# A change to a kernel

A Trainium2 kernel in raw Bass. Each change is traced through the code before it is run; then its result is given, and at the end why.

## The inputs

From the reference program:

~~~python
D_MODEL = 1024
BATCH = 1
SEQ = 512
DEPTH = 1
N_META = 16
HEAD_DIM = 64
SWA_Q_HEADS = D_MODEL // (2 * HEAD_DIM)
SWA_KV_HEADS = max(SWA_Q_HEADS // 4, 1)
SWA_GROUP = SWA_Q_HEADS // SWA_KV_HEADS
FOX_HEADS = D_MODEL // (2 * HEAD_DIM)
SWA_Q_W = SWA_Q_HEADS * HEAD_DIM
SWA_KV_W = SWA_KV_HEADS * HEAD_DIM
FOX_W = FOX_HEADS * HEAD_DIM
D_MIX = SWA_Q_W + FOX_W
OFF_QA = SWA_Q_W
OFF_KA = OFF_QA + SWA_KV_W
OFF_VA = OFF_KA + SWA_KV_W
OFF_QB = OFF_VA + FOX_W
OFF_KB = OFF_QB + FOX_W
OFF_VB = OFF_KB + FOX_W
D_PROJ = OFF_VB + FOX_HEADS
WINDOW = 128
BLOCK = 128
N_BUCKETS = 32
MAX_DISTANCE = 128
D_FF = -(-8 * D_MODEL // (3 * 256)) * 256
EPS = 1e-6
NEG_INF = -1e30
DEPTH_2 = 2
CONF_WIDTH = 512
CONF_KERNEL = 31
SC_WIDTH = 512
SC_KERNEL = 3
MLA_HEADS = 8
QK_NOPE = 64
QK_ROPE = 32
V_HEAD = 64
Q_LORA = 384
KV_LORA = 256
MLA_WIDTH = MLA_HEADS * V_HEAD
ROPE_THETA = 10000.0
Q_BLOCK = 128
N_BRANCH = 3
LN_EPS = 1e-5
RMS_EPS = 1e-6
ADA_SCALE = 0.5
def setup_inputs(seed=0):
    out = dict(first_inputs(seed))
    for name, value in second_inputs(seed + 1).items():
        if name != "x":
            out[name + "_2"] = value
    return out
def setup_inputs(seed=0):
    import zlib
    import numpy as np
    out = dict(_drawn_inputs(seed))
    spreads = {}
    factors = {'sinks': 8.0,
     'b_ada_2': 4.742,
     'conv_a_w_2': 3.335,
     'conv_a_b_2': 8.0,
     'ln_a_g_2': 8.0,
     'ln_a_b_2': 8.0,
     'w_a_out_2': 3.112,
     'q_norm_g_2': 8.0,
     'kv_norm_g_2': 8.0,
     'w_uq_2': 8.0,
     'w_ukv_2': 5.327,
     'w_c_out_2': 5.282}
    for name, (base, spread) in spreads.items():
        noise = np.random.default_rng([zlib.crc32(name.encode()), seed]).standard_normal(out[name].shape)
        drawn = base * np.exp(spread * noise) if base else spread * noise
        out[name] = __import__('jax').numpy.asarray(drawn.astype(out[name].dtype))
    for name, factor in factors.items():
        out[name] = (out[name] * factor).astype(out[name].dtype)
    return out
~~~

## The kernel

This version passes the check below. Parts that the changes do not touch are left out, as marked.

~~~python
import math
from contextlib import ExitStack
import numpy as np
import concourse.bass as bass
from concourse import mybir
ALU = mybir.AluOpType
ACT = mybir.ActivationFunctionType
AX = mybir.AxisListType
F32 = mybir.dt.float32
F32R = mybir.dt.float32r
I32 = mybir.dt.int32
P = 128
T = 512
NM = 16
D = 1024
KD = D // P
DH = 64
HEADS = 8
# ... lines 19 to 72 left out
        self.eng.wait_ge(self.sem, self.base + mark)
    def link(self, ins):
        self.need(self.mark(ins))
TF1, TF2 = 3 + NB + 1 + 3 + 6 + 6 + KF + KD - 1, 66
FILL1 = (5 + 3 + 4 + 4 + KF + 1, 4 + 3 + 4 + 4 + KF + 1)
FILL2 = 55
EARLY = KD // 2
SQ1, SQ2 = 4 * KD, 5 + 2 * KC + EARLY + KD
SPREADS1 = 4
SQUARES2 = 5 + KC + KD
NORM1, NORM2 = 4, 6
SP1, SP2 = 2 * KD, KD + 5 + 3 * KC + KD
OWN1, OWN2 = 134, 196
BATCHES = 2 * HEADS * 2
FOX_BATCHES = BATCHES // 2
# ... lines 88 to 96 stand in the diff
        t = i // KD
        return t, i % KD, KD, S_Q2 + t // 2, t % 2
    t = (i - n1) // 4
    return Q2_TILES + QA_TILES + t, (i - n1) % 4, 4, S_OF + t // 4, t % 4
def tiles_ended(j):
    return [dense_step(i)[0] for i in range(dense_until(j - 1), dense_until(j))
            if dense_step(i)[1] == dense_step(i)[2] - 1]
SPLITS = {j0 + k: (g, k) for j0, g in ((2, 8), (9, 9), (15, 10), (22, 11), (27, 12)) for k in range(4)}
def batch_head(j):
    return 2 * (j // 4) + j % 2
def batch_blocks(j):
    first = j // 2 % 2 == 0
    if j < FOX_BATCHES:
        return (0, 3) if first else (1, 2)
    return (0, 1) if first else (2, 3)
def batch_keys(j, b):
    return NM + P * (b + 1 if j < FOX_BATCHES else min(b, 1) + 1)
def batch_columns(j):
    first, second = batch_blocks(j)
    n1, n2 = batch_keys(j, first), batch_keys(j, second)
    c2 = T - NM if j < FOX_BATCHES and second == 3 else T
    return ((first, n1, 0, 0), (second, n2, c2, n1))
def batch_turned(j):
    first, second = batch_blocks(j)
    if j >= FOX_BATCHES:
# ... lines 122 to 125 left out
def program(nc, a, out):
    ctx = ExitStack()
    with ctx:
        base = (nc.sbuf_base + 31) // 32 * 32
        at = [base]
        def sb_at(name, shape, dt, offset):
            assert offset + 4 * int(np.prod(shape[1:])) <= nc.sbuf_usable_end // 32 * 32, name
            return nc.alloc_sbuf_tensor_at(name, shape, dt, offset=offset)
        def sb(name, shape, dt=F32, offset=None):
            if offset is not None:
                at[0] = offset
            t = sb_at(name, shape, dt, at[0])
            at[0] += (4 * int(np.prod(shape[1:])) + 31) // 32 * 32
            return t
# ... lines 140 to 144 left out
        Xh = sb_at("Xh", [P, KD, T], F32R, o_xh)
        o_xl = at[0]
        Xl1 = sb("Xl1", [P, KD, NM + T], F32R)
        Xf1 = sb_at("Xf1", [P, KD, NM + T], F32, o_xl)
        Xl = sb_at("Xl", [P, KD, T], F32R, o_xl)
        Xf = sb_at("Xf", [P, KD, T], F32, o_xl)
        o_wlo = at[0]
        w_raw = sb("w_raw", [P, NBUF, SLOT])
        w_lo = sb_at("w_lo", [P, NBUF, SLOT], F32R, o_wlo)
# ... lines 154 to 163 left out
        pos = sb_at("pos", [P, T], I32, at[0])
# ... lines 165 to 190 left out
        Qa = sb("Qa", [P, 4, T])
        o_kb = at[0]
        Kb = sb("Kb", [P, HEADS, NM + T])
        o_ka = at[0]
        at[0] += 4 * (NM + T)
        V = sb("V", [P, NB, 640])
        Vm = sb("Vm", [P, 640])
        y1 = sb_at("y1", [P, KD, T], F32, o_qb)
        o_fox = [in_phase(o_kb + 8 * (NM + T) * i) for i in range(4)]
        assert all(o + 8 * T <= o_kb + 8 * (NM + T) * (i + 1) for i, o in enumerate(o_fox))
        fox_h = [sb_at(f"fox_h{i}", [P, T], F32R, o_fox[i]) for i in range(4)]
        fox_l = [sb_at(f"fox_l{i}", [P, T], F32R, o_fox[i] + 4 * T) for i in range(4)]
# ... lines 203 to 210 left out
        PTm = sb("PTm", [P, 2, 2 * P], offset=o_p + 15040)
        o_end = at[0]
        brow = sb_at("brow", [P, HEADS, ROW], F32, o_qb)
        assert 4 * HEADS * ROW <= 4 * (HEADS + 4) * T
        tabb_hi = sb("tabb_hi", [33, HEADS, P], F32R, offset=o_p)
        o_hot = at[0]
        onehot = sb("onehot", [33, ROW])
        onehot_r = sb_at("onehot_r", [33, ROW], F32R, o_hot)
        tabb_lo = sb("tabb_lo", [33, HEADS, P], F32R)
        assert at[0] <= o_end
        cum_tri = sb("cum_tri", [P, NM + T], offset=o_end)
        metaT = sb("metaT", [P, KD, NM])
        sqm = sb("sqm", [P, KD, NM])
        accm = sb("accm", [P, NM])
        Rm = sb("Rm", [P, NM])
        wf = sb("wf", [P, KD, 8])
        wf_hi = sb("wf_hi", [P, KD, 8], F32R)
        wf_lo = sb("wf_lo", [P, KD, 8], F32R)
# ... lines 229 to 235 stand in the diff
        y = sb("y", [P, KD, T])
        act_h = sb("act_h", [P, 4, T], F32R)
        act_l = sb("act_l", [P, 4, T], F32R)
        ada_w = sb("ada_w", [P, 2, D])
        cact = sb("cact", [P, D])
        sgate = sb_at("sgate", [P, 2, T], F32, R0 + KF * 4 * T + 4 * D)
        ada_prod = sb("ada_prod", [P, D], offset=R0 + KF * 4 * T)
        Q = sb("Q", [P, HEADS, T], offset=R0)
        K = sb("K", [P, HEADS, T])
        Vc = sb("Vc", [P, NB, T])
        o_pc = at[0]
        Pc = sb("Pc", [P, tri(NB) * P])
        PTc = [sb("PTc0", [P, tri(NB) * P]), sb_at("PTc1", [P, tri(NB) * P], F32, o_sq + 4 * T)]
        o_yc = at[0]
# ... lines 250 to 282 left out
        def bank(b, n=T, p0=0, p1=P, c0=0):
            return ps[p0:p1, b * T + c0:b * T + c0 + n]
# ... lines 285 to 301 left out
        bank_read = [sem("bank_read0"), sem("bank_read1")]
# ... lines 303 to 337 left out
        pads_zero = sem("pads_zero")
# ... lines 339 to 345 left out
        s_full = sem("s_full")
# ... lines 347 to 350 left out
        pt_done = sem("pt_done")
# ... lines 352 to 388 left out
        def _(sp):
            for i in range(4):
                sp.dma_start(h[:, 2 * i:2 * i + 2, :], a["xT"][:, 2 * i:2 * i + 2, :]).then_inc(x_in[i], 16)
            def load(g):
                sp.dma_start(w_raw[:, g % NBUF, :], a["w"][g, :, :]).then_inc(w_landed[g % NBUF], 16)
            for g in range(N_SLOTS):
                if g >= NBUF:
                    sp.wait_ge(slot_done, g - NBUF + 1)
                load(g)
            for i in range(4):
                sp.wait_ge(ln_out, 2 * i + 2)
                sp.dma_start(out[:, 2 * i:2 * i + 2, :], h[:, 2 * i:2 * i + 2, :]).then_inc(out_done, 16)
            sp.wait_ge(out_done, 64)
        @block.gpsimd
# ... lines 403 to 409 stand in the diff
            pool.wait_ge(x_in[3], 16)
            for dst, src in ((mask, "mask"), (vec2, "vec2"), (ropec, "ropec"), (cum_tri, "cum_tri")):
                view = dst[:, :, :] if len(dst.shape) == 3 else dst[:, :]
                pool.dma_start(view, a[src]).then_inc(consts_in, 16)
            pool.dma_start(bfb[:, :], a["b_forget"].partition_broadcast(P)).then_inc(consts_in, 16)
            pool.dma_start(sinkb[:, :], a["sinks"].partition_broadcast(P)).then_inc(consts_in, 16)
            pool.dma_start(pos[:, :], a["positions"].partition_broadcast(P)).then_inc(pos_in, 16)
            def add_up(n, norm, tiles):
                if not (isinstance(norm, int) and norm == 0):
                    pool.wait_ge(consts_in, 16 * N_CONST)
                    pool.wait_ge(sum_full, norm)
                (first, s0, c0), (second, s1, c1) = tiles[:2]
                pool.wait_ge(s0, c0)
                pool.wait_ge(s1, c1)
                nc.gpsimd.tensor_tensor(acc[:, :], first, second, ALU.add).then_inc(sq_added, 2)
                for j, (src, ready, count) in enumerate(tiles[2:]):
# ... lines 426 to 430 left out
            for i in range(2):
                heads = slice(HEADS // 2 * i, HEADS // 2 * (i + 1))
# ... lines 433 to 436 left out
            nc.gpsimd.memset(Qb[DH:P, :, :], 0.0).then_inc(rows_zero, 1)
            def skew(dst, c0, n):
                src = scratch[:, c0:c0 + P * (ROW - 1)].rearrange("h (p r) -> p h r", r=ROW - 1)[:, :, 0:n]
# ... lines 440 to 446 left out
            pool.dma_start(Kb[64:65, :, :], cum[:, :]).then_inc(aug_in, 16)
# ... lines 448 to 457 left out
            for L in range(LAYERS):
# ... lines 459 to 466 left out
                nc.gpsimd.tensor_copy(K[DH:P, :, :], krope[DH:P, 0:1, :].to_broadcast([DH, HEADS, T])
# ... lines 468 to 478 left out
        def _(pe):
# ... lines 480 to 488 left out
            def keep_busy(n, o_, cols=P):
                for _ in range(n):
# ... lines 491 to 493 left out
            def w(g, c0, n=P):
                return w_hi[:, g % NBUF, c0:c0 + n], w_lo[:, g % NBUF, c0:c0 + n]
# ... lines 496 to 513 left out
            def token_sums(norm, n_added, late, b):
# ... lines 515 to 517 left out
                for t in range(NB):
                    last = nc.tensor.matmul(bank(b, 1, c0=t), acc[:, t * P:(t + 1) * P], ones[:, 0:1], start=t == 0,
                                            stop=not late and t == NB - 1)
                for i in late:
                    pe.wait_ge(sq_ready, KD * norm + i + 1)
                    for t in range(NB):
                        last = nc.tensor.matmul(bank(b, 1, c0=t), sq[:, i % 2, t * P:(t + 1) * P], ones[:, 0:1],
                                                start=False, stop=i == KD - 1 and t == NB - 1)
                last.then_inc(sum_full, 1)
            def spread(n, b):
                pe.wait_ge(diag_done, n)
                for t in range(NB):
                    last = nc.tensor.matmul(bank(b, P, c0=P * t), ones[:, :], tmp[:, 1, t * P:(t + 1) * P],
                                            start=True, stop=True)
                last.then_inc(r_spread, 1)
            def bias_row(hd):
# ... lines 534 to 538 left out
                for o_, c in ((bank(4, ROW_W), slice(0, ROW_W)), (bank(5, ROW_M), slice(ROW_W, ROW))):
# ... lines 540 to 542 left out
            HALF = (NM + T) // 2
            def joined(k, half):
                c = slice(HALF * half, HALF * (half + 1))
                return Xh1[:, k, c], Xl1[:, k, c]
            def keys_tile(g, j, first_row):
                wait_fill(fills, j)
                for k in range(KD):
# ... lines 550 to 552 left out
                    for half in range(2):
                        last = mm3(bank(2 * j + half, HALF), whi, wlo, *joined(k, half), k == 0, k == KD - 1)
# ... lines 555 to 557 left out
            def warm_up(n, b):
                for _ in range(n):
# ... lines 560 to 571 left out
            for k in range(KD):
                pe.wait_ge(lo_done, k + 1)
                split_ready(0, k // 2)
                for j in range(2):
                    whi, wlo = w(0, k * 2 * P + j * P)
                    for half in range(2):
                        last = mm3(bank(2 * j + half, HALF), whi, wlo, *joined(k, half), k == 0, k == KD - 1)
# ... lines 579 to 582 left out
            for half in range(2):
                for k in range(KD):
                    last = mm3(bank(B_O + half, HALF, 0, 8), wf_hi[:, k, :], wf_lo[:, k, :], *joined(k, half),
# ... lines 586 to 588 left out
            for t in range(NB):
                nc.tensor.transpose(bank(4, P, c0=P * t), va[:, NM + t * P:NM + (t + 1) * P], ident[:, :])
# ... lines 591 to 594 left out
            for t in range(NB):
                nc.tensor.transpose(bank(B_O, 8, c0=32 + 8 * t), cum[:, NM + t * P:NM + (t + 1) * P],
                                    ident[0:8, 0:8])
            nc.tensor.transpose(bank(B_O, 8, 0, NM, c0=32 + 8 * NB), cum[:, 0:NM], ident[0:8, 0:8]
# ... lines 599 to 603 left out
            for g in (3, 4):
                split_ready(g)
                for t in range(NB):
                    if g == 3 and t % 2 == 0:
                        pe.wait_ge(bank_read[t // 2], fills.f[t // 2].val())
                    for kk in range(4):
                        k = 4 * (g - 3) + kk
                        whi, wlo = w(g, kk * T, T)
                        c = slice(NM + t * P, NM + (t + 1) * P)
# ... lines 613 to 624 left out
                if g == 3:
# ... lines 626 to 629 left out
                    for t in range(NB):
                        last = nc.tensor.matmul(bank(B_ST, T - P * t, 0, 8, c0=P * t), ls[:, t, :],
                                                cum_tri[:, 0:T - P * t], start=False, stop=t == NB - 1)
                    last.then_inc(cum_full, 1)
            split_ready(5)
            for j in range(2):
                pe.wait_ge(v_read, 2 + j)
                pair_tile(5, j, fills, None, Xh1[:, :, NM:NM + T], Xl1[:, :, NM:NM + T], 1 - j
                          ).then_inc(tile_full if j == 0 else slot_done, 1)
            def buffer(j, c0, n, p1=P):
                return ps[0:p1, 2 * T * (1 + j % 2) + c0:2 * T * (1 + j % 2) + c0 + n]
            def fox_scores(j):
                hd = batch_head(j)
                for b, n, c0, _ in batch_columns(j):
                    q = Qb[:, hd, b * P:(b + 1) * P]
                    if b == 3:
                        nc.tensor.matmul(buffer(j, c0, NM), q, Kb[:, hd, 0:NM], start=True, stop=True)
                        last = nc.tensor.matmul(buffer(j, T, T), q, Kb[:, hd, NM:NM + T], start=True, stop=True)
# ... lines 648 to 676 stand in the diff
                for i, (_, _, _, r0) in enumerate(units):
                    nc.tensor.transpose(buffer(j, P * i, P, NM), Pr[:, j % 2, r0:r0 + NM], ident[:, :])
                r0_of = {b: r0 for b, _, _, r0 in units}
                for m_, (b, k) in enumerate(batch_turned(j)):
                    kk = k if j < FOX_BATCHES else k - max(b - 1, 0)
                    c = r0_of[b] + NM + P * kk
                    last = nc.tensor.transpose(buffer(j, 2 * P + P * m_, P), Pr[:, j % 2, c:c + P], ident[:, :])
                last.then_inc(t_full, 1)
            def values(j):
                if j % 4 == 1 and j >= 8:
                    pe.wait_ge(o_lo, j // 4 - 1)
                pe.wait_ge(pt_done, j + 1)
                first, second = batch_blocks(j)
                turned = batch_turned(j)
                def pair(x):
                    return x.rearrange("p (b q) -> p b q", b=2)
                heads = []
                for e in range(2):
                    hd = batch_head(j - 1 + e)
                    cols = slice(P + DH * hd, P + DH * (hd + 1)) if hd < HEADS else slice(DH * e, DH * (e + 1))
                    head = bank(B_O + j // 4 % 2, T, DH * e, DH * (e + 1)).rearrange("p (b q) -> p b q", b=NB)
                    both = head[:, first:second + 1:second - first, :]
                    heads.append((cols, head, both))
                for e, (cols, head, both) in enumerate(heads):
                    nc.tensor.matmul(both, Vm[:, cols], pair(PTm[:, e, :]), start=True, stop=False)
                m_ = 0
                while m_ < len(turned):
                    b, k = turned[m_]
                    n = 2 if m_ + 1 < len(turned) and turned[m_ + 1][1] == k else 1
                    c = slice(P * m_, P * (m_ + n))
                    m_ += n
                    for e, (cols, head, both) in enumerate(heads):
                        last = nc.tensor.matmul(both if n == 2 else head[:, b, :], V[:, k, cols],
                                                pair(PT[:, e, c]) if n == 2 else PT[:, e, c],
                                                start=False, stop=m_ == len(turned))
                last.then_inc(pv_done, 1)
# ... lines 713 to 715 left out
            def dense(until):
                nonlocal done
                for i in range(done, until):
                    tile, k, n, g, j = dense_step(i)
                    if k == 0:
                        split_ready(g)
                        wait_fill(fills, tile % 2)
                    if g < S_OF:
                        whi, wlo = w(g, k * 2 * P + j * P)
                        xh, xl = Xh1[:, k, NM:NM + T], Xl1[:, k, NM:NM + T]
                    else:
                        if tile == Q2_TILES + QA_TILES:
                            pe.wait_ge(o_lo, k + 1)
                        whi, wlo = w(g, k * T + j * P)
                        xh, xl = oh[k], ol[k]
                    last = mm3(bank(tile % 2), whi, wlo, xh, xl, k == 0, k == n - 1)
                    if k == n - 1:
                        last.then_inc(slot_done if j == (1 if g < S_OF else 3) else tile_full, 1)
                done = until
            def window_step(k, tiles):
                pe.wait_ge(o_lo, 4 + k + 1)
                for j in tiles:
                    if k == 0 and j < 2:
                        wait_fill(fills, j)
                    whi, wlo = w(S_OW, k * T + j * P)
# ... lines 741 to 766 stand in the diff
                window_step(k, (2, 3))
            window_step(3, range(4))
            for j in range(2):
                fills.f[j].add(1)
            split_ready(S_OW + 1)
            for j in range(4):
                pe.wait_ge(bank_read[j % 2], fills.f[j % 2].val(-1))
                fills.take(j % 2)
                for k in range(4):
                    whi, wlo = w(S_OW + 1, k * T + j * P)
                    last = mm3(bank(j), whi, wlo, oh[4 + k], ol[4 + k], k == 0, k == 3)
                last.then_inc(slot_done if j == 3 else tile_full, 1)
            def two_slots(g, ready, b0, norm=None):
                split_ready(g)
# ... lines 781 to 853 left out
            for L in range(LAYERS):
# ... lines 855 to 910 left out
                for hd in range(HEADS):
# ... lines 912 to 917 left out
                    for b in range(NB):
                        pe.wait_ge(p2_done, U0 + (NB * hd + b + 1))
                        for k in range(b + 1):
                            last = nc.tensor.transpose(bank(2 + b, P, c0=P * k),
# ... lines 922 to 929 left out
                    for b in range(NB):
                        for k in range(b + 1):
                            for e in range(2):
                                last = nc.tensor.matmul(bank(B_O, P, DH * e, DH * (e + 1), c0=P * b),
                                                        Vc[:, k, DH * (hd - 1 + e):DH * (hd + e)],
# ... lines 935 to 949 left out
                for br, (yh, yl) in enumerate(((yc_h, yc_l), (yb_h, yb_l))):
# ... lines 951 to 974 left out
                def block_sums(b, src, start, stop=False):
                    for t in range(NB):
                        last = nc.tensor.matmul(bank(b, 1, c0=t), src[:, t * P:(t + 1) * P], ones[:, 0:1],
# ... lines 978 to 989 left out
                for i in range(2):
                    pe.wait_ge(diag_done, SPREADS1 + 2 * L + i + 1)
                    for t in range(NB):
                        last = nc.tensor.matmul(bank(B_O + i, P, c0=P * t), ones[:, :], tmp[:, i, t * P:(t + 1) * P],
# ... lines 994 to 999 left out
        def _(sc):
            def act_(o_, i_, f, **kw):
                return nc.scalar.activation(o_, i_, f, **kw)
            def slot_hi(g, part=None):
# ... lines 1004 to 1008 left out
                c = slice(0, SLOT) if part is None else slice(part * SLOT // 4, (part + 1) * SLOT // 4)
                last = act_(w_hi[:, g % NBUF, c], w_raw[:, g % NBUF, c], ACT.Copy)
# ... lines 1011 to 1018 left out
            def hi(dst, n, k, src=None):
                sc.wait_ge(t_ready, n + 1)
                act_(dst, tmp[:, k % 2, :] if src is None else src, ACT.Copy).then_inc(hi_done, 1)
# ... lines 1022 to 1033 left out
            def bias_row(hd):
                sc.wait_ge(brow_full, hd + 1)
                act_(brow[:, hd, 0:ROW_W], bank(4, ROW_W), ACT.Copy)
                act_(brow[:, hd, ROW_W:ROW], bank(5, ROW_M), ACT.Copy).then_inc(brow_done, 1)
# ... lines 1038 to 1042 left out
            for j in range(KD):
                sc.wait_ge(x_in[j // 2], 16)
                square(h[:, j, :], j, j)
                if j == 1:
                    sc.wait_ge(meta_in, 32)
                    act_(sqm[:, :, :], metaT[:, :, :], ACT.Square, scale=D ** -0.5).then_inc(meta_sq, 1)
                    act_(wf_hi[:, :, :], wf[:, :, :], ACT.Copy).then_inc(wf_ready, 1)
                if j == 5:
                    sc.wait_ge(meta_full, 1)
                    act_(Rm[:, :], bank(B_O, NM), ACT.Sqrt, bias=eps[:, 0:1]).then_inc(meta_rt, 1)
            slot_hi(0, 0)
            token_root(0, B_ST)
            for part in range(1, 4):
                slot_hi(0, part)
            for j in range(KD):
                hi(Xh1[:, j, :], j, j, Xf1[:, j, :])
# ... lines 1059 to 1070 stand in the diff
            slot_hi(2)
            sc.wait_ge(logits_full, 1)
            act_(cum[:, 0:HALF], bank(B_O, HALF, 0, 8), ACT.Copy)
            act_(cum[:, HALF:2 * HALF], bank(B_ST, HALF, 0, 8), ACT.Copy).then_inc(logits_read, 1)
            def keys_read(s, j):
                full(tf, s, j == 1)
                for e in range(2):
                    hd = 4 * (s - 1) + 2 * j + e
                    for half in range(2):
                        last = act_(Kb[0:DH, hd, HALF * half:HALF * (half + 1)],
                                    bank(2 * j + half, HALF, DH * e, DH * (e + 1)), ACT.Copy)
                last.then_inc(bank_read[j], 1)
            bias_row(0)
            keys_read(1, 0)
            bias_row(1)
# ... lines 1086 to 1107 left out
            act_(Vm[0:NM, P:P + T], bank(4, T, 0, NM), ACT.Copy).then_inc(bank_read[0], 1)
            def queries_read(hd0, b):
                for e in range(2):
                    last = act_(Qb[0:DH, hd0 + e, :], bank(b, T, DH * e, DH * (e + 1)), ACT.Copy, scale=-0.125)
# ... lines 1112 to 1119 left out
            def exps(j):
                k0 = 2 * (j % 2)
                base = 2 * T * (1 + j % 2)
                sc.wait_ge(max_done, j + 1)
                if j >= 2:
                    sc.wait_ge(t_full, j - 1)
                if j >= FOX_BATCHES:
                    i = batch_head(j) - HEADS
                    hs = i // 2 + 4 * (i % 2)
                    act_(esink[:, k0:k0 + 2], nmax[:, k0:k0 + 2], ACT.Exp, bias=sinkb[:, hs:hs + 1]
                         ).then_inc(sink_done, 1)
                for i, (_, n, c0, r0) in enumerate(batch_columns(j)):
                    act_(Pr[:, j % 2, r0:r0 + n], ps[:, base + c0:base + c0 + n], ACT.Exp, scale=-1.0,
                         bias=nmax[:, k0 + i:k0 + i + 1], accum_out=rsum[:, k0 + i:k0 + i + 1]).then_inc(exp_done, 1)
            def turned_copy(j):
                c = 2 * T * (1 + j % 2)
                n = P * len(batch_turned(j))
                sc.wait_ge(t_full, j + 1)
                if j >= 2:
                    sc.wait_ge(pv_done, j // 2)
                act_(PT[:, j % 2, 0:n], ps[:, c + 2 * P:c + 2 * P + n], ACT.Copy)
                act_(PTm[0:NM, j % 2, :], ps[0:NM, c:c + 2 * P], ACT.Copy).then_inc(pt_done, 1)
            def out_hi(i):
                sc.wait_ge(pv_done, 2 * (i + 1))
                if i == 4:
                    sc.wait_ge(slot_done, S_OF)
                act_(oh[i], bank(B_O + i % 2), ACT.Copy).then_inc(o_hi, 1)
            def dense_read(t):
                last = t % 2 == 1 if t < Q2_TILES + QA_TILES else (t - Q2_TILES - QA_TILES) % 4 == 3
                g = S_Q2 + t // 2 if t < Q2_TILES + QA_TILES else S_OF + (t - Q2_TILES - QA_TILES) // 4
                full(tf, g, last)
                if t < Q2_TILES:
                    queries_read(4 + 2 * t, t % 2)
                elif t < Q2_TILES + QA_TILES:
                    act_(Qa[:, t - Q2_TILES, :], bank(t % 2), ACT.Copy, scale=-0.125).then_inc(bank_read[t % 2], 1)
                else:
# ... lines 1156 to 1172 stand in the diff
                for j in range(4):
                    full(tf, s, j == 3)
                    n = 4 * (s - S_OW) + j
                    sc.wait_ge(bank_read[j % 2], FILL1[j % 2] - KF - 4 + n // 2)
                    square(y1[:, n, :], KD + n, n)
                    if n == 2:
                        slot_hi(S_GU)
                    if n == 4:
                        slot_hi(S_GU + 1)
            token_root(1, B_ST)
            for j in range(KD):
                sc.wait_ge(t_ready, KD + j + 1)
                act_(Xh[:, j, :], h[:, j, :], ACT.Identity, scale=vec1[:, 2 * KD + j:2 * KD + j + 1]
                     ).then_inc(hi_done, 1)
# ... lines 1187 to 1190 left out
            act_(R[:, :], bank(B_O), ACT.Copy).then_inc(r_copied, 1)
            sc.wait_ge(c_in, 16)
            act_(cact[:, :], cact[:, :], ACT.Silu).then_inc(cact_done, 1)
            def down_hi(q):
                if q >= 2:
                    sc.wait_ge(slot_done, q + (S_DOWN - 1))
                for kk in range(2):
                    act_(act_h[:, 2 * (q % 2) + kk, :], act[:, 2 * q + kk, :], ACT.Copy).then_inc(ah_done, 1)
# ... lines 1199 to 1227 left out
            for L in range(LAYERS):
# ... lines 1229 to 1239 left out
                for k in range(5):
# ... lines 1241 to 1245 left out
                    act_(lat[:, k, :], bank(LAT_BANK[k]), ACT.Copy).then_inc(bank_read[k % 2], 1)
# ... lines 1247 to 1253 left out
                act_(krope[96:P, 0, :], krope[64:96, 0, :], ACT.Copy).then_inc(kpe_both, 1)
# ... lines 1255 to 1266 left out
                for j in range(4):
                    full(tf, G + L_UKV, False)
                    for e in range(2):
                        last = act_(K[0:DH, 2 * j + e, :], bank(j, T, DH * e, DH * (e + 1)), ACT.Copy,
                                    scale=-MLA_SCALE)
                    last.then_inc(bank_read[j % 2], 1)
                for t in range(NB):
                    full(tf, G + L_UKV, t == NB - 1)
                    act_(Vc[:, t, :], bank(VC_BANK[t]), ACT.Copy).then_inc(bank_read[t % 2], 1)
# ... lines 1276 to 1287 left out
                for hd in range(HEADS):
# ... lines 1289 to 1296 left out
                    for b in range(NB):
# ... lines 1298 to 1300 left out
                        act_(PTc[hd % 2][:, P * tri(b):P * tri(b + 1)], bank(2 + b, P * (b + 1)), ACT.Copy
# ... lines 1302 to 1307 left out
                for s in range(8):
# ... lines 1309 to 1311 left out
                    act_(btmp[:, s % 2, :], bank(0), ACT.Copy if s < 4 else ACT.Silu).then_inc(bank_read[0], 1)
# ... lines 1313 to 1315 left out
                def scale_h(j):
                    if L == 0:
                        act_(h[:, j, :], h[:, j, :], ACT.Copy, scale=DEEPNORM_ALPHA).then_inc(h_scaled, 1)
# ... lines 1319 to 1357 left out
                for s in range(2):
                    next_hi(L_M + 17 + s)
                    tf.add(3)
                    for j in range(4 * s, 4 * s + 4):
                        sc.wait_ge(t_ready, split0 + (KD + 17 + j + 1))
                        act_(Xh[:, j, :], m[:, j, :], ACT.Copy).then_inc(hi_done, 1)
# ... lines 1364 to 1386 left out
        def _(ve):
# ... lines 1388 to 1395 left out
            def slot_lo(g, part=None):
                if g >= N_SLOTS:
                    return
                ve.wait_ge(w_hi_done, 4 * g + (4 if part is None else part + 1))
                c = slice(0, SLOT) if part is None else slice(part * SLOT // 4, (part + 1) * SLOT // 4)
                last = tt(w_lo[:, g % NBUF, c], w_raw[:, g % NBUF, c], w_hi[:, g % NBUF, c], ALU.subtract)
                last.then_inc(w_lo_done, 4 if part is None else 1)
# ... lines 1403 to 1405 left out
            def split(items, n0, k0):
                for i, (pre, _, _) in enumerate(items):
# ... lines 1408 to 1458 left out
            for part in range(2):
                slot_lo(0, part)
            ve.wait_ge(r_spread, 1)
            for j in range(KD):
                stt(Xf1[:, j, NM:NM + T], h[:, j, :], vec1[:, j:j + 1], bank(5), ALU.mult, ALU.mult).then_inc(t_ready, 1)
                if j:
                    rest(j - 1, 0, Xh1[:, j - 1, :], Xl1[:, j - 1, :], src=Xf1[:, j - 1, :])
                if 1 <= j < 3:
                    slot_lo(0, j + 1)
            rest(KD - 1, 0, Xh1[:, KD - 1, :], Xl1[:, KD - 1, :], src=Xf1[:, KD - 1, :])
            slot_lo(1)
            ve.wait_ge(tables_in, 16 * 3)
            own.link(ts(ntab[:, :], tab[:, :], -1.0, None, ALU.mult))
            nc.vector.tensor_copy(onehot_r[:, :], onehot[:, :])
            for hd in range(HEADS):
                t = ts(tabb_hi[:, hd, :], ones[0:33, :], ntab[:, hd:hd + 1], None, ALU.mult)
            own.link(t)
            for hd in range(HEADS):
                last = stt(tabb_lo[:, hd, :], ones[0:33, :], ntab[:, hd:hd + 1], tabb_hi[:, hd, :],
# ... lines 1478 to 1484 stand in the diff
            ts(nsink[:, :], sinkb[:, :], -1.0, None, ALU.mult).then_inc(nsink_done, 1)
            slot_lo(2)
            nc.vector.memset(Kb[64:66, :, :], 1.0)
            ve.wait_ge(f_full, 1)
            for t in range(NB):
                last = tt(fx[:, t, :], bank(B_O, 8, c0=32 + 8 * t), bfb[:, :], ALU.add)
            last.then_inc(f_biased, 1)
            tt(fx[0:NM, NB, :], bank(B_O, 8, 0, NM, c0=32 + 8 * NB), bfb[0:NM, :], ALU.add).then_inc(f_biased, 1)
            ve.wait_ge(f_log, 1)
            stt(ls[:, :, :], fx[:, :, :], 0.0, fa[:, :, :], ALU.min, ALU.subtract).then_inc(ls_done, 1)
            slot_lo(3)
            slot_lo(4)
            slot_lo(5)
            ang, cnt = sq[:, 0, :], sq[:, 1, :]
# ... lines 1499 to 1521 left out
            nc.vector.memset(rope_q[0:DH, :], 1.0).then_inc(ada_done, 1)
            slot_lo(6)
            slot_lo(7)
            def maxima(j):
                k0 = 2 * (j % 2)
                base = 2 * T * (1 + j % 2)
                ve.wait_ge(s_full, j + 1)
                for i, (b, n, c0, _) in enumerate(batch_columns(j)):
                    if j < FOX_BATCHES:
                        add, first = mask[:, 384 - P * b:384 - P * b + n], 3e38
                    else:
                        hd = batch_head(j) - HEADS
                        hs = hd // 2 + 4 * (hd % 2)
                        add, first = (bias1 if b else bias0)[:, hs, :], nsink[:, hs:hs + 1]
                    s = ps[:, base + c0:base + c0 + n]
                    last = nc.vector.tensor_tensor_reduce(s, s, add, 1.0, first, ALU.add, ALU.min,
                                                          nmax[:, k0 + i:k0 + i + 1])
                last.then_inc(max_done, 1)
            def normed(j):
                k0 = 2 * (j % 2)
                k = slice(k0, k0 + 2)
                if j >= FOX_BATCHES:
                    ve.wait_ge(exp_done, 2 * j + 2)
                    ve.wait_ge(sink_done, j - FOX_BATCHES + 1)
                    own.link(tt(rsum[:, k], rsum[:, k], esink[:, k], ALU.add))
                    own.link(nc.vector.reciprocal(rinv[:, k], rsum[:, k]))
                for i, (_, n, _, r0) in enumerate(batch_columns(j)):
                    c = slice(k0 + i, k0 + i + 1)
                    if j < FOX_BATCHES:
                        ve.wait_ge(exp_done, 2 * j + i + 1)
                        own.link(nc.vector.reciprocal(rinv[:, c], rsum[:, c]))
                    p = Pr[:, j % 2, r0:r0 + n]
                    last = ts(p, p, rinv[:, c], None, ALU.mult)
                last.then_inc(p_done, 1)
            def out_lo(i):
# ... lines 1557 to 1573 stand in the diff
                if j == 1:
                    ve.wait_ge(sum_full, 1)
                    tt(acc[:, :], sq[:, 0, :], sq[:, 1, :], ALU.add).then_inc(sq_added, 2)
                else:
                    ve.wait_ge(sq_added, KD + j)
                    tt(acc[:, :], acc[:, :], sq[:, j % 2, :], ALU.add).then_inc(sq_added, 1)
            tf.n = TF1 - (KD - 1) - KF - (S_GU - S_OW) * 3
            for s in range(S_OW, S_GU):
                for j in range(4):
                    full(tf, s, j == 3)
                    n = 4 * (s - S_OW) + j
                    tt(y1[:, n, :], bank(j), y1[:, n, :], ALU.add).then_inc(bank_read[j % 2], 1)
                    if n > 1:
                        add_y_square(n - 1)
                    if n == 2:
                        slot_lo(S_GU)
                    if n == 5:
                        slot_lo(S_GU + 1)
# ... lines 1592 to 1613 left out
            for part in range(2):
                slot_lo(S_GU + 2, part)
            token_roots(2)
            for part in range(2, 4):
                slot_lo(S_GU + 2, part)
# ... lines 1619 to 1631 left out
            for t in range(KF):
# ... lines 1633 to 1635 left out
                if t:
                    slot_lo(S_GU + t + 2)
# ... lines 1638 to 1647 left out
            for q in range(1, KF // 2):
                slot_lo(S_DOWN + q + 1)
# ... lines 1650 to 1677 left out
            for part in range(2):
                slot_lo(SLOTS1 + 1, part)
# ... lines 1680 to 1682 left out
            for j in range(KD):
# ... lines 1684 to 1690 left out
                if 1 <= j < 3:
                    slot_lo(SLOTS1 + 1, j + 1)
# ... lines 1693 to 1695 left out
            for L in range(LAYERS):
# ... lines 1697 to 1702 left out
                def next_lo(s):
                    slot_lo(G + s)
# ... lines 1705 to 1880 left out
                for s in range(4):
                    next_lo(L_WO + s + 1)
                    for j in range(2):
# ... lines 1884 to 1901 left out
                        if jj == EARLY + 2:
# ... lines 1903 to 1905 left out
                            slot_lo(SLOTS1 + SLOTS2 * (L + 1) + 1)
# ... lines 1907 to 1969 left out
def _slot(*parts):
    flat = [np.concatenate(tiles, axis=2).reshape(P, -1) for tiles in parts]
    flat = np.concatenate(flat, axis=1)
    return np.pad(flat, ((0, 0), (0, SLOT - flat.shape[1])))
def _stream(x):
# ... lines 1975 to 1989 left out
    heads = [np.concatenate([r(DH * i, DH), r(DH * (4 + i), DH)]) for i in range(4)]
# ... lines 1991 to 2001 left out
    for l in range(LAYERS):
# ... lines 2003 to 2018 left out
        nope = [_tile(ukv, np.concatenate([r(256 * i, DH), r(256 * i + 128, DH)])) for i in range(4)]
        v = _tile(ukv, np.concatenate([r(128 * hd + DH, DH) for hd in range(8)]))
# ... lines 2021 to 2083 left out
~~~

## The check

Each version is built for the chip and then run in the instruction-level simulator with its race detector on. The run must end, and the outputs must be finite and agree with the reference within bounds. A version can fail by a data race, a semaphore race, a deadlock, NaN or inf, wrong values, a read of memory that it has not written, or a refusal by the build. The simulator fills memory that was never written with NaN and refuses most reads of bytes that still belong to an earlier tile.

## Change 1, to the kernel above

~~~diff
--- before.py
+++ after.py
@@ -88,9 +88,14 @@
 S_Q2, S_QA, S_OF, S_OW = 6, 7, 9, 11
 Q2_TILES, QA_TILES, OF_TILES = 2, 4, 8
 DENSE_STEPS = KD * (Q2_TILES + QA_TILES) + 4 * OF_TILES
-FIRST_STEPS = 7
+FIRST_STEPS, MID_STEPS = 7, 2
+PAIRS = BATCHES // 2
 def dense_until(j):
-    return FIRST_STEPS + -(-(j + 1) * (DENSE_STEPS - FIRST_STEPS) // BATCHES)
+    def after_pair(p):
+        return FIRST_STEPS + -(-(p + 1) * (DENSE_STEPS - FIRST_STEPS) // PAIRS)
+    if j % 2 or j == BATCHES - 2:
+        return after_pair(j // 2)
+    return after_pair(j // 2 - 1) + MID_STEPS
 def dense_step(i):
     n1 = KD * (Q2_TILES + QA_TILES)
     if i < n1:
@@ -229,7 +234,7 @@
         fx = sb("fx", [P, NB + 1, 8])
         fa = sb("fa", [P, NB + 1, 8])
         ls = sb("ls", [P, NB + 1, 8])
-        Ka = [sb_at("Ka0", [P, NM + T], F32, o_ka), sb("Ka1", [P, NM + T])]
+        Ka = sb_at("Ka", [P, NM + T], F32, o_ka)
         cum = sb("cum", [8, NM + T], offset=o_p + 10816)
         ncum = sb("ncum", [8, NM + T], offset=o_p + 10816 + 2112)
         act = sb("act", [P, KF, T], offset=R0)
@@ -403,7 +408,7 @@
         def _(pool):
             pool.dma_start(ident[:, :], a["ident"]).then_inc(first_in, 16)
             pool.dma_start(vec1[:, :], a["vec1"]).then_inc(first_in, 16)
-            for i, pad in enumerate((Vm[:, :], PTm[:, :, :], Ka[0][DH:P, :], Ka[1][0:DH, :], Kb[DH:P, :, :])):
+            for i, pad in enumerate((Vm[:, :], PTm[:, :, :], Kb[DH:P, :, :])):
                 if i:
                     pool.wait_ge(pads_zero, i)
                 nc.gpsimd.memset(pad, 0.0).then_inc(pads_zero, 1)
@@ -648,29 +653,35 @@
                     else:
                         last = nc.tensor.matmul(buffer(j, c0, n), q, Kb[:, hd, 0:n], start=True, stop=True)
                 return last
-            def swa_scores(j):
-                i, kv = (j - FOX_BATCHES) // 4, j % 2
-                for b, n, c0, _ in batch_columns(j):
-                    q = Qa[:, i, b * P:(b + 1) * P]
-                    if b < 2:
-                        last = nc.tensor.matmul(buffer(j, c0, n), q, Ka[kv][:, 0:n], start=True, stop=True)
-                    else:
-                        nc.tensor.matmul(buffer(j, c0, NM), q, Ka[kv][:, 0:NM], start=True, stop=True)
-                        last = nc.tensor.matmul(buffer(j, c0 + NM, 2 * P), q,
-                                                Ka[kv][:, NM + P * (b - 1):NM + P * (b + 1)], start=True, stop=True)
-                return last
-            def scores(j):
-                if j >= 2:
-                    pe.wait_ge(pt_done, j - 1)
-                if j == 4:
+            def window_scores(p):
+                i = (p - PAIRS // 2) // 2
+                units = batch_columns(2 * p)
+                for u, (b, n, c0, _) in enumerate(units):
+                    pieces = [(c0, slice(0, n))] if b < 2 else \
+                        [(c0, slice(0, NM)), (c0 + NM, slice(NM + P * (b - 1), NM + P * (b + 1)))]
+                    for c, keys in pieces:
+                        for e in range(2):
+                            r = slice(DH * e, DH * (e + 1))
+                            last = nc.tensor.matmul(buffer(2 * p + e, c, keys.stop - keys.start),
+                                                    Qa[r, i, b * P:(b + 1) * P], Ka[r, keys], start=True, stop=True)
+                            if u == 1 and c != c0 or u == 1 and len(pieces) == 1:
+                                last.then_inc(s_full, 1)
+            def scores(p):
+                if p:
+                    pe.wait_ge(pt_done, 2 * p)
+                if p == 2:
                     pe.wait_ge(bank_read[1], q1_fill)
-                if j == FOX_BATCHES // 2:
+                if p == PAIRS // 4:
                     for b in range(2):
                         pe.wait_ge(bank_read[b], q2_fills[b])
-                if j >= FOX_BATCHES and j % 4 == 0:
-                    i = (j - FOX_BATCHES) // 4
+                if p >= PAIRS // 2 and p % 2 == 0:
+                    i = (p - PAIRS // 2) // 2
                     pe.wait_ge(bank_read[i % 2], qa_fills[i])
-                (fox_scores if j < FOX_BATCHES else swa_scores)(j).then_inc(s_full, 1)
+                if p < PAIRS // 2:
+                    for j in (2 * p, 2 * p + 1):
+                        fox_scores(j).then_inc(s_full, 1)
+                else:
+                    window_scores(p)
             def transposes(j):
                 pe.wait_ge(p_done, j + 1)
                 units = batch_columns(j)
@@ -741,26 +752,26 @@
                     last = mm3(bank(j), whi, wlo, oh[4 + k], ol[4 + k], k == 0, k == 3)
                     if k == 3:
                         last.then_inc(slot_done if j == 3 else tile_full, 1)
-            pe.wait_ge(pads_zero, 5)
+            pe.wait_ge(pads_zero, 3)
             pe.wait_ge(cum_done, 2)
             pe.wait_ge(aug_in, 32)
             pe.wait_ge(v_read, 1 + NB)
             pe.wait_ge(bank_read[0], fills.f[0].val())
             q1_fill = fills.f[1].val()
             scores(0)
-            scores(1)
             dense(dense_until(-1))
-            for j in range(BATCHES):
-                transposes(j)
-                dense(dense_until(j))
-                if j + 2 < BATCHES:
-                    scores(j + 2)
-                if j == BATCHES - 1:
+            for p in range(PAIRS):
+                transposes(2 * p)
+                transposes(2 * p + 1)
+                dense(dense_until(2 * p))
+                if p + 1 < PAIRS:
+                    scores(p + 1)
+                else:
                     split_ready(S_OW)
                     window_step(0, (0, 1))
                     window_step(1, (0, 1))
-                if j % 2:
-                    values(j)
+                values(2 * p + 1)
+                dense(dense_until(2 * p + 1))
             assert done == DENSE_STEPS
             window_step(2, (0, 1))
             for k in range(3):
@@ -1059,12 +1070,9 @@
             slot_hi(1)
             HALF = (NM + T) // 2
             full(tf, 0, False)
-            sc.wait_ge(pads_zero, 5)
-            for kv in range(2):
-                r = slice(DH * kv, DH * (kv + 1))
-                act_(Ka[kv][r, 0:HALF], bank(0, HALF, DH * kv, DH * (kv + 1)), ACT.Copy)
-                last = act_(Ka[kv][r, HALF:2 * HALF], bank(1, HALF, DH * kv, DH * (kv + 1)), ACT.Copy)
-            last.then_inc(bank_read[0], 1)
+            sc.wait_ge(pads_zero, 3)
+            act_(Ka[:, 0:HALF], bank(0, HALF), ACT.Copy)
+            act_(Ka[:, HALF:2 * HALF], bank(1, HALF), ACT.Copy).then_inc(bank_read[0], 1)
             full(tf, 0, True)
             act_(va[:, 0:HALF], bank(2, HALF), ACT.Copy).then_inc(bank_read[1], 1)
             act_(va[:, HALF:2 * HALF], bank(3, HALF), ACT.Copy).then_inc(va_copied, 1)
@@ -1156,17 +1164,23 @@
                     act_(y1[:, t - Q2_TILES - QA_TILES, :], bank(t % 2), ACT.Copy).then_inc(bank_read[t % 2], 1)
             sc.wait_ge(aug_in, 32)
             act_(warm[:, :], eps[:, 0:1], ACT.Exp)
-            exps(0)
-            for j in range(BATCHES):
-                if j + 1 < BATCHES:
-                    exps(j + 1)
-                turned_copy(j)
+            def after_batch(j):
                 for t in tiles_ended(j):
                     dense_read(t)
                 if j in SPLITS:
                     slot_hi(*SPLITS[j])
-                if j % 4 == 0 and j:
-                    out_hi(j // 4 - 1)
+            exps(0)
+            exps(1)
+            for p in range(PAIRS):
+                turned_copy(2 * p)
+                turned_copy(2 * p + 1)
+                after_batch(2 * p)
+                if p + 1 < PAIRS:
+                    exps(2 * p + 2)
+                    exps(2 * p + 3)
+                after_batch(2 * p + 1)
+                if p % 2 == 0 and p:
+                    out_hi(p // 2 - 1)
             out_hi(7)
             act_(warm[:, :], eps[:, 0:1], ACT.Sqrt)
             for s in range(S_OW, S_GU):
@@ -1478,7 +1492,7 @@
                            ALU.mult, ALU.subtract)
             last.then_inc(tabb_done, 1)
             ve.wait_ge(va_turned, 1)
-            ve.wait_ge(pads_zero, 5)
+            ve.wait_ge(pads_zero, 3)
             nc.vector.tensor_copy(V[:, :, 0:P], bank(4).rearrange("p (k q) -> p k q", k=NB))
             nc.vector.tensor_copy(Vm[0:NM, 0:P], bank(5, P, 0, NM)).then_inc(v_read, 1)
             ve.wait_ge(consts_in, 16 * N_CONST)
@@ -1557,17 +1571,22 @@
                 ve.wait_ge(o_hi, i + 1)
                 tt(ol[i], bank(B_O + i % 2), oh[i], ALU.subtract).then_inc(o_lo, 1)
             maxima(0)
-            for j in range(BATCHES):
-                normed(j)
-                if j + 1 == FOX_BATCHES:
+            maxima(1)
+            for p in range(PAIRS):
+                normed(2 * p)
+                normed(2 * p + 1)
+                if p + 1 == PAIRS // 2:
                     ve.wait_ge(bias_in, 64)
                     ve.wait_ge(nsink_done, 1)
-                if j + 1 < BATCHES:
-                    maxima(j + 1)
-                if j - 1 in SPLITS:
-                    slot_lo(*SPLITS[j - 1])
-                if j % 4 == 1 and j > 4:
-                    out_lo(j // 4 - 1)
+                if p + 1 < PAIRS:
+                    maxima(2 * p + 2)
+                    maxima(2 * p + 3)
+                for j in (2 * p - 2, 2 * p - 1):
+                    if j in SPLITS:
+                        slot_lo(*SPLITS[j])
+                if p % 2 == 0 and p > 1:
+                    out_lo(p // 2 - 1)
+            slot_lo(*SPLITS[BATCHES - 2])
             out_lo(7)
             def add_y_square(j):
                 ve.wait_ge(sq_ready, KD + j + 1)
~~~

### Trace

1. Hunks in order.
 - `dense_until` becomes pair-based, with `MID_STEPS = 2` and `PAIRS = 16`.
 - `Ka` becomes one tile at `o_ka`, and Ka1 goes.
 - The Pool pads shrink to three memsets (Vm, PTm, Kb rows 64-127).
 - `window_scores(p)` replaces `swa_scores`, using 64-row operands. It touches banks 2-5 and `s_full`.
 - The PE loop, ACT loop and DVE loop go by pairs.
 - The ACT key copy writes all of Ka in two instructions.
 - Three `pads_zero` waits go from 5 to 3.

2. Dense schedule: DENSE_STEPS = 8*6 + 32 = 80, and after_pair(p) = 7 + ceil(73(p+1)/16). For j = -1, `j % 2` is 1, giving 7. Then:
 - j=0: 9, j=1: 12, j=2: 14, j=3: 17, j=7: 26, j=10: 32.
 - j=14: 41, j=17: 49, j=19: 53, j=24: 64.
 - j=28: 73, j=29: 76, j=30: 80, j=31: 80.

 It never decreases, and `assert done == DENSE_STEPS` holds. Tiles 0 to 5 end in calls 0, 3, 7, 10, 14, 17. The output tiles 6 to 13 end in 19, 21, 22, 24, 26, 28, 29, 30.

3. Ka contents: are all 128 rows written before PE reads them? `act_(Ka[:, 0:HALF], bank(0, HALF))` and its twin cover columns 0-527 on every partition. Rows 0-63 hold kv 0 and rows 64-127 hold kv 1, as the old copies did by `DH * kv`. One increment of bank_read[0] remains, on the later copy, and PE waits that semaphore to `fills.f[0].val()` before `scores(0)`. With no zero padding, the contraction is restricted by `Qa[r, ...]` and `Ka[r, keys]`. Both start on partition 0 or 64 together, a legal row position, so the products with zero rows simply vanish.

4. Pads: the enumeration is 0, 1, 2, so `pads_zero` ends at 3. All three printed consumers wait for 3, and Kb is the third. A stale wait for 5 would hang; none is printed. Vm, PTm and Kb stay zeroed before use. The removed Ka memsets needed no other wait.

5. window_scores operands. For p=8, i=0 and units are b=0 (144 keys, c0=0) and b=1 (272 keys, c0=512). For p=9, b=2 and b=3 split into 16 and 256 columns, at c0 and c0+16. Key slices are 144:400 for b=2 and 272:528 for b=3, inside 528. Each output stays in one bank. Old index (j-16)//4 equals (p-8)//2 for both members of a pair.

6. Increments of s_full. With b=1, `len(pieces) == 1` gives one per e. With b=3, only the piece with `c != c0` increments, one per e. So s_full rises by two per pair, even batch first. Has the even buffer all its writes at the first increment? Yes: its last matmul carries it, and the Trainium skill's tensor-engine page states that matmuls complete in program order.

7. Do the two row tiles collide in PSUM? The PSUM page warns that different row tiles of TensorE must not write one bank × quadrant together. e=0 always writes buffer(2p), banks 2-3, and e=1 always writes buffer(2p+1), banks 4-5. No bank is shared. While ACT or DVE handles banks 2-3 after the first increment, the only PE write left goes to bank 5. Every matmul has start=True and stop=True, so clearing a bank's bits harms no accumulation.

8. First pair. PE issues scores(0); s_full reaches 2. DVE maxima(0), (1) give max_done 2. ACT exps(0), (1) give exp_done 4. DVE normed(0), (1) give p_done 2. PE transposes(0), (1) give t_full 2. ACT turned_copy(0), (1) give pt_done 2. PE dense to 9, scores(1) waits pt_done 2, then values(1). No cycle.

9. Middle trip p=4. transposes(8) and (9) wait p_done 9 and 10. scores(5) waits pt_done 10. values(9) waits o_lo 1, which out_lo(0) gave at DVE p=2 after ACT out_hi(0) at p=2 with pv_done 2. ACT exps(10) waits max_done 11 and t_full 9; turned_copy(8) waits pv_done 4, from values(7). All these precede without circularity.

10. Could scores(p+1) overwrite data in use? pt_done 2p+2 follows both turned copies, and each of those follows transposes, normed and exps of its batch. Pr slot reuse is covered by t_full j-1. PT reuse is covered by pv_done j//2. nmax is rewritten by maxima(2p+2) only after s_full, which hangs behind ACT's exps. rsum and esink are rewritten after max_done, posted after normed(2p) on the same DVE queue. transposes(2p) write banks 2-3 while exps(2p+1) may read 4-5, which are separate banks.

11. Query readiness. scores(2) needs heads 2 and 3: q1_fill. scores(4) needs heads 4-7, from tiles 0 and 1, read in after_batch(0) and (3), ACT p=0 and 1. scores(8) at PE p=7 needs tile 2, read in after_batch(7), ACT p=3. scores(10), (12), (14) need tiles 3, 4, 5, read at ACT p=5, 7, 8. Each has its `qa_fills[i]` wait.

12. Dense waits. A tile needs tile t-2 read; the shortest distance between that end and this start is 5 steps, and the longest call has 4, so they never share a call. Calls 2p need after_batch(2p-1), which ACT reaches after exps(2p+1), fed by scores(p), already issued. Calls 2p+1 need after_batch(2p), which ACT places before exps(2p+2). Step 51 (k=3) needs o_lo 4: out_lo(3) at DVE p=8, PE there at p=9. Closed.

13. Weight splits. Slot 8 parts land at batches 2-5, used at step 32 in call 11. Slot 9 parts 9-12, used at step 48 in call 17. Slot 10 parts 15-18, used in call 25. Slot 11 parts 22-25, used after call 30. Slot 12 parts 27-30: DVE takes 27 at p=14, 28 and 29 at p=15, and 30 through `slot_lo(*SPLITS[BATCHES - 2])`. None is lost or doubled. NBUF is left out; slot 10's split at batch 15 precedes slot 8's end at 17, so this schedule needs NBUF of at least 3. The old step formula also ended slot 8 at batch 17 (step 47 needs (j+1)*73/32 above 40), so the passing code already implied it.

14. Last pair, p=15. dense(80) needs tile 11's read, after_batch(28). window_step(0) needs o_lo 5 and bank reads of tiles 12 and 13; after_batch(30) follows turned_copy(31), which needs only t_full. window_step(1) needs o_lo 6, from DVE p=12. values(31) gives pv_done 16, then out_hi(7), out_lo(7), and window_step(3) with o_lo 8. window_step(0, (2, 3)) writes banks 2-3 only after values(31) waited pt_done 32.

15. Overlays. fox_h[0] and fox_l[0] lie on Kb heads 0 and 1; out_hi(0) waits pv_done 2, later in PE order than scores(1), their last reader. fox_h[1] to [3] follow likewise. y1 is first written at tile 6, long after the last fox score. `out_hi(4)` at p=10 waits slot_done 9, reached in call 17. Counts of own.link and tile reads keep number and order.

16. Weighing: no fault was found. The riskiest new access is the pair of concurrent row-tile matmuls, closed by `buffer(2 * p + e, ...)`, which puts them in different banks. Next is the single Ka, closed by the two 128-partition copies. Remaining doubt lies in omitted lines. The forecast is a pass.

Verdict before the run: it passes the check (chance of passing: 86 in 100).

### Result

The version passed the check. It also gave the right result on a Trainium2 chip.

## Why change 1 passed

A near version read memory that it had not written, or went out of bounds:

~~~text
RuntimeError: Attempt to read data for sbuf tensor w_lo_57 (id: 14) accessed memory that's potentially conflicting with
  - w_raw_56 (line 138, 
~~~

From that version to this one:

~~~diff
--- before.py
+++ after.py
@@ -1587,4 +1587,5 @@
                 if p % 2 == 0 and p > 1:
                     out_lo(p // 2 - 1)
+            slot_lo(*SPLITS[BATCHES - 2])
             out_lo(7)
             def add_y_square(j):
~~~

The easiest thing to lose was the residual split of slot 12. `SPLITS` gives its four parts to batches 27 to 30. In the new DVE loop, trip p handles `for j in (2 * p - 2, 2 * p - 1)`. The last trip, p=15, therefore handles 28 and 29, and batch 30 falls outside. `slot_lo(*SPLITS[BATCHES - 2])` after the loop is that call: slot 12, part 3. PE needs it because the `window_step`s end and the next tiles read `w(S_OW + 1, k * T + j * P)`, whose k=3 columns are part 3.

The near version differs only by lacking that line. `w_lo` is placed over `w_raw` at `o_wlo`, so without the subtraction those bytes still belong to the raw weights. The message says so: a read of `w_lo_57` met bytes of `w_raw_56`. It does not name the slot or the reading instruction. Slot 12, part 3, read by PE, is the likely pair, since it is the only split the missing line performs. That PE passed its wait, probably on increments from later slots, is an inference, as `split_ready` is left out. The deciding rule comes from the message and the code's overlay.

For the paired matmuls, `buffer(2 * p + e, ...)` keeps the two row tiles in different PSUM banks, which the PSUM page requires.

The trace in hindsight. The forecast was right. Step 13 decided the matter: DVE takes 27 at p=14, 28 and 29 at p=15, and 30 after the loop. The near run confirms that this call is needed.

Step 12 is false in "the longest call has 4": `dense(dense_until(-1))` runs 7 steps. They all belong to tile 0, so its conclusion stands.

Step 11 is false in "scores(4) needs heads 4-7": by `batch_head`, pair 4 reads heads 4 and 5, and heads 6 and 7 are first read by scores(6). The code waits for both tiles before scores(4), so the conclusion stands.

Step 14 is false in "turned_copy(31), which needs only t_full": it also waits `pv_done` 15, given by values(29) at PE p=14, before the last trip, so there is no cycle.

Step 13's NBUF bound rests on a left-out value, and step 4 covers printed waits only. The pass settles these doubts for this version in the simulator, and the chip run gave the right result.

To carry over. When a loop that performs deferred work one batch late is regrouped into pairs, list which batch indices the last trip covers and check that each remaining table entry, here batch 30, still gets its call before the overlaid buffer is read.
